# A change to a kernel

A Trainium2 kernel in Tile for eight cores. Each change is traced through the code before it is run; then its result is given, and at the end why.

## The inputs

From the reference program:

~~~python
D_MODEL = 2048
BATCH = 1
SEQ = 512
DEPTH = 1
D_MIX = D_MODEL
SSD_WIDTH = D_MIX // 2
ATT_WIDTH = D_MIX - SSD_WIDTH
SSD_HEAD_DIM = 64
SSD_HEADS = SSD_WIDTH // SSD_HEAD_DIM
SSD_GROUPS = 2
SSD_STATE = 128
SSD_CHUNK = 128
CONV_WIDTH = 4
CONV_CH = SSD_WIDTH + 2 * SSD_GROUPS * SSD_STATE
ATT_HEAD_DIM = 64
ATT_HEADS = ATT_WIDTH // ATT_HEAD_DIM
ATT_KV_HEADS = 4
ATT_GROUP = ATT_HEADS // ATT_KV_HEADS
KV_WIDTH = ATT_KV_HEADS * ATT_HEAD_DIM
CMP_BLOCK = 32
CMP_STRIDE = 16
CMP_HIDDEN = 256
SEL_BLOCK = 64
N_SELECT = 16
WINDOW = 512
Q_BLOCK = 128
N_BRANCH = 3
ROPE_THETA = 500000.0
ROPE_DIM = ATT_HEAD_DIM // 4
D_FF = -((-8 * D_MODEL) // (3 * 256)) * 256
NORM_EPS = 1e-6
NEG_INF = -1e30
FORCE_SCORE = 1e4
IN_WIDTHS = (SSD_WIDTH, CONV_CH, SSD_HEADS, ATT_WIDTH, KV_WIDTH, KV_WIDTH, KV_WIDTH, KV_WIDTH, KV_WIDTH, KV_WIDTH, ATT_HEADS * N_BRANCH)
D_IN = sum(IN_WIDTHS)
kernel_name = 'hymba_ssd_nsa_hybrid_block'
_drawn_inputs = setup_float32
def setup_float32(seed: int = 0) -> dict:
    key = jax.random.key(0)
    k = jax.random.split(key, 24)
    f32 = jnp.float32
    L = DEPTH
    def dense(kk, shape, fan_in):
        return jax.random.normal(kk, shape, f32) * fan_in ** -0.5
    def gain(kk, shape):
        return 1.0 + 0.05 * jax.random.normal(kk, shape, f32)
    dt = jnp.exp(jax.random.uniform(k[5], (L, SSD_HEADS), f32, math.log(1e-3), math.log(1e-1)))
    return {
        'x': jax.random.normal(k[0], (BATCH, SEQ, D_MODEL), f32),
        'attn_norm_w': gain(k[1], (L, D_MODEL)),
        'w_in': dense(k[2], (L, D_MODEL, D_IN), D_MODEL),
        'conv_w': dense(k[3], (L, CONV_WIDTH, CONV_CH), CONV_WIDTH),
        'conv_b': 0.01 * jax.random.normal(k[4], (L, CONV_CH), f32),
        'dt_bias': dt + jnp.log(-jnp.expm1(-dt)),
        'a_log': jnp.log(jax.random.uniform(k[6], (L, SSD_HEADS), f32, 1.0, 16.0)),
        'd_skip': 1.0 + 0.1 * jax.random.normal(k[7], (L, SSD_HEADS), f32),
        'ssd_norm_w': gain(k[8], (L, SSD_WIDTH)),
        'cmp_w1_k': dense(k[9], (L, CMP_BLOCK * ATT_HEAD_DIM, CMP_HIDDEN), CMP_BLOCK * ATT_HEAD_DIM),
        'cmp_w2_k': dense(k[10], (L, CMP_HIDDEN, ATT_HEAD_DIM), CMP_HIDDEN),
        'cmp_w1_v': dense(k[11], (L, CMP_BLOCK * ATT_HEAD_DIM, CMP_HIDDEN), CMP_BLOCK * ATT_HEAD_DIM),
        'cmp_w2_v': dense(k[12], (L, CMP_HIDDEN, ATT_HEAD_DIM), CMP_HIDDEN),
        'cmp_pe_k': 0.1 * jax.random.normal(k[13], (L, CMP_BLOCK, ATT_HEAD_DIM), f32),
        'cmp_pe_v': 0.1 * jax.random.normal(k[14], (L, CMP_BLOCK, ATT_HEAD_DIM), f32),
        'w_out': dense(k[15], (L, D_MIX, D_MODEL), D_MIX),
        'ffn_norm_w': gain(k[16], (L, D_MODEL)),
        'w_gate': dense(k[17], (L, D_MODEL, D_FF), D_MODEL),
        'w_up': dense(k[18], (L, D_MODEL, D_FF), D_MODEL),
        'w_down': dense(k[19], (L, D_FF, D_MODEL), D_FF),
        'final_norm_w': gain(k[20], (D_MODEL,)),
    }
def setup_float32(seed=0):
    import zlib
    import numpy as np
    out = dict(_drawn_inputs(seed))
    spreads = {}
    factors = {'conv_b': 6.661, 'cmp_pe_k': 33.153, 'cmp_pe_v': 3.48}
    for name, (base, spread) in spreads.items():
        noise = np.random.default_rng([zlib.crc32(name.encode()), seed]).standard_normal(out[name].shape)
        drawn = base * np.exp(spread * noise) if base else spread * noise
        out[name] = jnp.asarray(drawn.astype(out[name].dtype))
    for name, factor in factors.items():
        out[name] = (out[name] * factor).astype(out[name].dtype)
    return out
def setup_inputs():
    return {k: jnp.asarray(v).astype(jnp.bfloat16) for k, v in setup_float32(0).items()}
~~~

## The kernel

This version passes the check below. Parts that the changes do not touch are left out, as marked.

~~~python
import numpy as np
import ml_dtypes
from concourse import mybir
import concourse.bass as bass
BF = mybir.dt.bfloat16
F32 = mybir.dt.float32
ACT = mybir.ActivationFunctionType
ALU = mybir.AluOpType
AX = mybir.AxisListType
ALL = [list(range(8))]
EIGHT = ("core_a", "core_b", "hbm")
NEG = -float(2.0 ** 99)
EPS = 1e-6
EXPSET = "exp_and_others"
def input_shard_spec():
    return {
        "w_gate": (None, None, EIGHT),
        "w_up": (None, None, EIGHT),
        "w_down": (None, EIGHT, None),
        "w_out": (None, None, EIGHT),
        "dt_bias": (None, EIGHT),
        "a_log": (None, EIGHT),
        "ssd_norm_w": (None, EIGHT),
        "ffn_norm_w": (None, EIGHT),
        "final_norm_w": (EIGHT,),
    }
# ... lines 27 to 63 left out
def kernel(tc, ins, outs):
    nc = tc.nc
    V, S, G, T, SP = nc.vector, nc.scalar, nc.gpsimd, nc.tensor, nc.sync
    E = mybir.EngineType
# ... lines 68 to 74 left out
    with tc.sbuf_pool(name="ar", bufs=1) as arp, tc.sbuf_pool(name="sb", bufs=1) as sb, \
            tc.psum_pool(name="pmm", bufs=3) as pmm, \
            tc.psum_pool(name="pat", bufs=3) as pat, \
            tc.psum_pool(name="psm", bufs=1) as psm, \
            tc.psum_pool(name="pxc", bufs=1) as pxc, \
            tc.manual_schedule(engines={E.PE, E.DVE, E.Activation, E.SP}):
        def big(shape, name):
            return pmm.tile(shape, F32, name=name, tag="mm")
        def att(shape, name):
            return pat.tile(shape, F32, name=name, tag="at")
        smb = psm.tile([128, 2, 512], BF, name="smb")
        turn = [0]
        def med(shape, dt, name):
            s_ = smb[:, turn[0]]
            turn[0] ^= 1
            n = int(np.prod(shape[1:]))
            s_ = s_[:, 0:n] if dt == BF else s_.bitcast(F32)[:, 0:n]
            if len(shape) == 3:
                return s_.rearrange("p (a b) -> p a b", a=shape[1])
            if len(shape) == 4:
                return s_.rearrange("p (a b c) -> p a b c", a=shape[1], b=shape[2])
            return s_
        xcb = pxc.tile([128, 512], F32, name="xcb")
        XOFF = {"stp": 0, "rbp": 0, "vec": 256, "hidk": 320, "hidv": 384, "cpk": 472, "cpv": 256, "acp": 448, "ysq": 456, "hsp": 460, "fsp": 464}
        def xch(shape, dt, name):
            o_ = XOFF[name if name[:3] == "hid" else name[:3]]
            n = int(np.prod(shape[1:]))
            s_ = xcb[:, o_:o_ + n] if dt == F32 else xcb[:, o_:o_ + n // 2].bitcast(BF)
            if len(shape) == 3:
                return s_.rearrange("p (a b) -> p a b", a=shape[1])
            if len(shape) == 4:
                return s_.rearrange("p (a b c) -> p a b c", a=shape[1], b=shape[2])
            return s_
        def run(gen):
            for _ in gen:
                pass
        def weave(*gens):
            live = list(gens)
            while live:
                for x_ in list(live):
                    if next(x_, "end") == "end":
                        live.remove(x_)
        def seq(*gens):
            for x_ in gens:
                yield from x_
        def gate(tile, dep):
            V.tensor_copy(tile, dep)
        def collect(dsts, srcs, pats, key):
            with tc.collective(replica_groups=ALL, shared_outs=list(dsts), sems=len(dsts)) as cc:
                ns = [cc.remote_dma_broadcast_einops(d, s_, remote_sem=sm_, **{key: p_}) for d, s_, p_, sm_ in zip(dsts, srcs, pats, cc.sems)]
                for d, n, sm_ in zip(dsts, ns, cc.sems):
                    cc.wait_inc(sm_, n, acquire=[d])
        def ag(dst, src):
            collect([dst], [src], ["R p f -> S p R f"], "repeat")
        S.preload_act_table_set(EXPSET)
        idt = sb.tile([128, 128], BF, name="idt")
        rowsa = sb.tile([128, 128], BF, name="rowsa")
        V.memset(rowsa[:], 0.0)
        xq = arp.tile([128, 1024], BF, name="xq", offset=82208)
# ... lines 134 to 136 left out
        cf = sb.tile([128, cf_np.shape[1]], F32, name="cf")
        wv = ins["w_in"][0].rearrange("(k p) c -> p k c", p=128)
        wt = {}
        WOFF = {"ksw": (16416, 128), "q": (20512, 128), "bc": (24608, 128), "X": (28704, 128), "dg": (32800, 8), "v": (33056, 128), "kcvc": (37152, 128), "z": (41248, 128)}
        for nm, (o_, w_) in WOFF.items():
            wt[nm] = arp.tile([128, 16, w_], BF, name="w_" + nm, offset=o_)
        def wload(nm, parts):
            c = 0
            for st, n in parts:
                SP.dma_start(out=wt[nm][:, :, c:c + n], in_=wv[:, :, bass.ds(st, n)])
                c += n
                if nm != "ksw":
                    small()
# ... lines 150 to 157 left out
        for nm in "BCX":
            u = arp.tile([128, 515], BF, name="u" + nm, offset=125216 + 3072 + 1056 * "BCX".index(nm))
            V.memset(u[:, 0:3], 0.0)
            upad[nm] = u
        vpad = sb.tile([128, 4, 2, 2, 128], BF, name="vpad")
        vcmp = sb.tile([128, 2, 128], BF, name="vcmp")
        kcmp = sb.tile([128, 2, 31], BF, name="kcmp")
        kpad = sb.tile([128, 2, 2, 512], BF, name="kpad")
        pcz_ = [sb.tile([128, 2, 2, 128], BF, name=f"pcz{i}") for i in range(2)]
        prevp = sb.tile([128, 4, 2, 128], BF, name="prevp")
        xdtp = sb.tile([128, 2, 2, 2, 128], BF, name="xdtp")
        hidk = sb.tile([128, 2, 31], BF, name="hidk")
        hidv = sb.tile([128, 2, 128], BF, name="hidv")
        kcvc = sb.tile([128, 512], BF, name="kcvc")
        ksw = sb.tile([128, 512], BF, name="ksw")
        hO = sb.tile([128, 2, 512], F32, name="hO")
        aT5 = sb.tile([128, 256], BF, name="aT5")
        rows = sb.tile([128, 128], BF, name="rows")
        rows1 = sb.tile([128, 128], BF, name="rows1")
# ... lines 177 to 180 left out
        payA = arp.tile([128, 4, 128], BF, name="payA", offset=84256)
        payB = arp.tile([128, 257], F32, name="payB", offset=85280)
        payBb = payB[:].bitcast(BF)
        junk = arp.tile([128, 1024], BF, name="junk", offset=80160)
# ... lines 185 to 191 left out
        anwf = sb.tile([128, 8], F32, name="anwf")
        V.tensor_copy(anwf[:], p[:, 0:8])
        S.activation(junk[:], xq[:], ACT.Square, accum_out=payB[:, 256:257])
        V.tensor_tensor(out=payA[:], in0=xtp[0], in1=anwf[:, 0:4].unsqueeze(2).broadcast_to([128, 4, 128]), op=ALU.mult)
        V.tensor_tensor(out=payBb[:, 0:512].rearrange("p (k t) -> p k t", k=4), in0=xtp[1], in1=anwf[:, 4:8].unsqueeze(2).broadcast_to([128, 4, 128]), op=ALU.mult)
        xa = arp.tile([128, 8, 512], BF, name="xa", offset=0)
        xb = arp.tile([128, 8, 257], F32, name="xb", offset=8192)
        collect([xa[:], xb[:]], [payA[:].rearrange("p k t -> p (k t)"), payB[:]], ["R p f -> S p R f"] * 2, "repeat")
        xav = xa[:].rearrange("p (t c) f -> p c t f", c=2)
        xbv = xb[:].bitcast(BF).rearrange("p (t c) f -> p c t f", c=2)
        def xTv(c, kk, ts):
            if kk < 4:
                return xav[:, c, ts, kk * 128:kk * 128 + 128]
            return xbv[:, c, ts, (kk - 4) * 128:(kk - 4) * 128 + 128]
        KO = [(c, kk) for kk in range(8) for c in range(2)]
        gate(wt["q"][0:1, 0, 0:1], payBb[0:1, 0:1])
# ... lines 208 to 210 left out
        for nm, src, n in (("cwBC", cwv[:, 1024:1536].rearrange("w (s g c) -> w s g c", s=2, g=2)[:, :, bass.ds(g, 1), :].rearrange("w s o c -> w s (o c)"), 8),
                           ("cbBC", cbv[0, 1024:1536].rearrange("(s g c) -> s g c", s=2, g=2)[:, bass.ds(g, 1), :].rearrange("s o c -> s (o c)"), 2),
                           ("cwX", cwv[:, bass.ds(pid * 128, 128)], 4), ("cbX", cbv[:, bass.ds(pid * 128, 128)], 1),
                           ("pek", ins["cmp_pe_k"][0].rearrange("(t q) d -> t (q d)", q=2), 16), ("pev", ins["cmp_pe_v"][0].rearrange("(t q) d -> t (q d)", q=2), 16),
                           ("snw", ins["ssd_norm_w"][:, :], 1),
                           ("fnw", ins["ffn_norm_w"][0].rearrange("(k p) -> k p", p=128), 2),
# ... lines 217 to 222 left out
        def small(n=1):
            for _ in range(n):
                if smalls:
                    o_, i_ = smalls.pop(0)
                    SP.dma_start(out=o_, in_=i_)
        ubc = sb.tile([128, 256], BF, name="ubc")
        landBC = arp.tile([128, 8, 256], BF, name="landBC", offset=45344)
        cb = sb.tile([128, cb_np.shape[1]], BF, name="cb")
        def C(n, rows=128):
            o, w = off[n]
            return cb[0:rows, o:o + w]
        ones = C("ones")
        dtal = sb.tile([128, 4], BF, name="dtal")
        dskip = sb.tile([128, 1], BF, name="dskip")
        w1 = {}
        w2 = sb.tile([128, 2, 192], BF, name="w2")
        xo = sb.tile([128, 4, 256], BF, name="xo")
        for i, s_ in enumerate("kv"):
            w1[s_] = arp.tile([128, 16, 256], BF, name="w1" + s_, offset=55584 + 8192 * i)
        wo = arp.tile([128, 16, 256], BF, name="wo", offset=71968)
        smalls[2:2] = [(dtal[:, 0:2], ins["dt_bias"][0:1, :].broadcast_to([128, 2])), (dtal[:, 2:4], ins["a_log"][0:1, :].broadcast_to([128, 2]))]
        for h in range(2):
            smalls.append((dskip[64 * h:64 * h + 64, :], ins["d_skip"][0][bass.ds(pid * 2 + h, 1)].rearrange("(a o) -> a o", o=1).broadcast_to([64, 1])))
        wload("q", [(2576 + pid * 128, 128)])
        wload("bc", [(2048 + sel * 256 + g * 128, 128)])
        wload("dg", [(2560 + pid * 2, 2), (5136 + pid * 6, 6)])
        SP.dma_start(out=cb[:], in_=cb_d[:, :])
        small()
        wload("v", [(4368 + kvh * 64, 64), (4880 + kvh * 64, 64)])
        def loads2():
            gate(wt["X"][0:1, 0, 0:1], ubc[0:1, 0:1])
            wload("X", [(1024 + pid * 128, 128)])
            small()
            wload("kcvc", [(3600 + kvh * 64, 64), (3856 + kvh * 64, 64)])
            small()
            for i, s_ in enumerate("kv"):
                SP.dma_start(out=w1[s_][:], in_=ins["cmp_w1_" + s_][0].rearrange("(t d) c -> d t c", d=128))
                for o_ in ((0, 64) if s_ == "k" else (128,)):
                    SP.dma_start(out=w2[:, :, o_:o_ + 64], in_=ins["cmp_w2_" + s_][0].rearrange("(m p) d -> p m d", p=128))
                if s_ == "k":
                    wload("z", [(pid * 128, 128)])
            small(20)
            SP.dma_start(out=wo[:], in_=ins["w_out"][0].rearrange("(k p) c -> p k c", p=128))
            SP.dma_start(out=xo[:], in_=ins["x"][0].rearrange("(t p) d -> p t d", p=128)[:, :, bass.ds(pid * 256, 256)])
        wgu = {}
        GOFF = {("g", 0): (80160, 256), ("u", 0): (88352, 256), ("g", 256): (96544, 384), ("u", 256): (108832, 384)}
        def load_gu(lo):
            for n in "gu":
                o_, w_ = GOFF[n, lo]
                t = wgu[n, lo] = arp.tile([128, 16, w_], BF, name=f"w{n}{lo}", offset=o_)
                for kk in range(2):
                    SP.dma_start(out=t[:, 8 * kk:8 * kk + 8], in_=ins["w_gate" if n == "g" else "w_up"][0].rearrange("(k p) c -> p k c", p=128)[:, 8 * kk:8 * kk + 8, lo:lo + w_])
        def load_gu5():
            wgu[5] = arp.tile([128, 16, 128], BF, name="wgu5", offset=121120)
            gate(wgu[5][0:1, 0, 0:1], H[1]["payt"][:].bitcast(BF)[0:1, 256:257])
            for i, n in enumerate(("w_gate", "w_up")):
                SP.dma_start(out=wgu[5][:, :, 64 * i:64 * i + 64], in_=ins[n][0].rearrange("(k p) c -> p k c", p=128)[:, :, 640:704])
        def rsqrt(dst, src, n, w):
            tmp = sb.tile([128, w], F32, name="rs_tmp", tag="rs_tmp", bufs=2)
            V.tensor_scalar(out=tmp[:], in0=src, scalar1=1.0 / n, scalar2=EPS, op0=ALU.mult, op1=ALU.add)
            G.tensor_tensor(out=dst, in0=tmp[:], in1=mhalf[:, 0:w], op=ALU.pow)
        def rbcast(r, nt, nm):
            p = big([128, 512], "rbp" + nm)
            for t in range(nt):
                T.matmul(p[:, t * 128:t * 128 + 128], lhsT=r[:, t:t + 1].broadcast_to([128, 128]), rhs=identf, start=True, stop=True)
            b = sb.tile([128, nt * 128], F32, name="rb" + nm)
            V.tensor_copy(b[:], p[:, 0:nt * 128])
            return b
        def silu(dst, xh, shape, P=128):
            t = sb.tile(shape, BF, name="th", tag=f"th{shape[1]}", bufs=2)
            S.activation(t[0:P], xh, ACT.Tanh)
            V.scalar_tensor_tensor(out=dst, in0=t[0:P], scalar=1.0, in1=xh, op0=ALU.add, op1=ALU.mult)
        def proj(nm, p, ts):
            for i, (c, kk) in enumerate(KO):
                T.matmul(p, lhsT=wt[nm][:, c * 8 + kk, :], rhs=xTv(c, kk, ts), start=i == 0, stop=i == 15)
                if i % 8 == 7:
                    yield
        def flat(p):
            return p[:].rearrange("p t f -> p (t f)")
        ALLT = slice(0, 4)
        H = [dict(), dict()]
        D0 = {}
        pk = big([128, 4, 128], "pj_ksw")
        run(proj("ksw", pk[:], ALLT))
        sst = sb.tile([128, 4], F32, name="sst")
        xs = xb[:].rearrange("p (t c) f -> p t c f", c=2)
        V.tensor_tensor(out=sst[:], in0=xs[:, :, 0, 256], in1=xs[:, :, 1, 256], op=ALU.add)
        rt = sb.tile([128, 4], F32, name="rt")
        rsqrt(rt[:], sst[:], 2048, 4)
        rb = rbcast(rt, 4, "x")
        V.tensor_tensor(out=ksw[:], in0=flat(pk), in1=rb[:], op=ALU.mult)
        q = sb.tile([128, 512], BF, name="q")
        qr = sb.tile([128, 512], BF, name="qr")
        pq_ = big([128, 4, 128], "pj_q")
        run(proj("q", pq_[:], ALLT))
        V.tensor_tensor(out=q[:], in0=flat(pq_), in1=rb[:], op=ALU.mult)
        pb_ = big([128, 2, 128], "pj_bc")
        run(proj("bc", pb_[:], bass.ds((pt_ % 2) * 2, 2)))
        V.tensor_tensor(out=ubc[:], in0=flat(pb_), in1=rb[:, bass.ds((pv % 2) * 256, 256)], op=ALU.mult)
        ag(landBC[:], ubc[:])
        loads2()
        vecp = xch([128, 128], BF, "vecp1")
        T.transpose(vecp, rows1[:], ident)
        vec1 = sb.tile([128, 16], F32, name="vec1")
        V.tensor_copy(vec1[:], vecp[:, 0:16])
        bcw = vec1[:, 0:8].rearrange("p (w s) -> p s w", s=2)
        convw = {"B": bcw[:, 0], "C": bcw[:, 1], "X": vec1[:, 10:14]}
        hcb = sb.tile([128, 3], F32, name="hcb")
        V.tensor_scalar(out=hcb[:, 0:2], in0=vec1[:, 8:10], scalar1=0.5, scalar2=None, op0=ALU.mult)
        V.tensor_scalar(out=hcb[:, 2:3], in0=vec1[:, 14:15], scalar1=0.5, scalar2=None, op0=ALU.mult)
        dgs = {}
        for nm in "BCX":
            dg = arp.tile([128, 4, 128], BF, name="dg" + nm, offset=125216 + 1024 * "BCX".index(nm))
            for w in range(4):
                if nm == "X":
                    V.tensor_scalar(out=dg[:, w, :], in0=ident, scalar1=convw[nm][:, w:w + 1], scalar2=None, op0=ALU.mult)
                else:
                    S.activation(dg[:, w, :], ident, ACT.Copy, scale=convw[nm][:, w:w + 1])
            dgs[nm] = dg
        V_ = {}
        def vcol(nm):
            return V_["vec"][:, ro[nm][0]:ro[nm][0] + ro[nm][1]]
        def g_vec():
            vecp = xch([128, 128], BF, "vecp")
            T.transpose(vecp, rows[:], ident)
            V_["vec"] = sb.tile([128, 64], F32, name="vec")
            V.tensor_copy(V_["vec"][:], vecp[:, 0:64])
            yield
        tok = sb.tile([128, 4, 8], F32, name="tok")
        def g_dg():
            p = att([128, 4, 8], "dgp")
            for t in range(4):
                for i, (c, kk) in enumerate(KO):
                    T.matmul(p[:, t, :], lhsT=xTv(c, kk, t), rhs=wt["dg"][:, c * 8 + kk, :], start=i == 0, stop=i == 15)
            V.tensor_tensor(out=tok[:], in0=p[:], in1=rt[:].unsqueeze(2).broadcast_to([128, 4, 8]), op=ALU.mult)
            yield
        def g_v():
            for hf in range(2):
                p = att([128, 2, 128], f"vp{hf}")
                for t in range(2):
                    for i, (c, kk) in enumerate(KO):
                        T.matmul(p[:, t, :], lhsT=xTv(c, kk, 2 * hf + t), rhs=wt["v"][:, c * 8 + kk, :], start=i == 0, stop=i == 15)
                        if i % 8 == 7:
                            yield
                ts = slice(2 * hf, 2 * hf + 2)
                for b in range(2):
                    V.tensor_tensor(out=vpad[:, ts, b, 0, 0:64], in0=p[:, :, 64 * b:64 + 64 * b], in1=rt[:, ts].unsqueeze(2).broadcast_to([128, 2, 64]), op=ALU.mult)
                G.tensor_copy(vpad[:, ts, :, 1, 64:128], vpad[:, ts, :, 0, 0:64])
            yield
        def g_X(hf):
            c0 = 256 * hf
            p = big([128, 2, 128], f"pj_X{hf}")
            for i, (c, kk) in enumerate(KO):
                T.matmul(p[:], lhsT=wt["X"][:, c * 8 + kk, :], rhs=xTv(c, kk, slice(2 * hf, 2 * hf + 2)), start=i == 0, stop=i == 15)
                if i % 8 == 7:
                    yield
            V.tensor_tensor(out=upad["X"][:, 3 + c0:259 + c0], in0=flat(p), in1=rb[:, c0:c0 + 256], op=ALU.mult)
            yield
        def g_z():
            p = big([128, 4, 128], "pj_z")
            yield from proj("z", p[:], ALLT)
            zh = sb.tile([128, 512], BF, name="zh", tag="xh", bufs=2)
            V.scalar_tensor_tensor(out=zh[:], in0=flat(p), scalar=0.5, in1=rb[:], op0=ALU.mult, op1=ALU.mult)
            yield
            zs = sb.tile([128, 512], BF, name="zs")
            silu(zs[:], zh[:], [128, 512])
            D0["zs"] = zs
        cX = sb.tile([128, 512], BF, name="cX")
        D0["cX"] = cX
        def g_conv(nm, c0=0, n=512):
            if nm != "X":
                D0["c" + nm] = sb.tile([128, 512], BF, name=f"c{nm}")
            p = big([128, 512], f"cv{nm}{c0}")
            for w in range(4):
                T.matmul(p[:, 0:n], lhsT=dgs[nm][:, w, :], rhs=upad[nm][:, c0 + w:c0 + w + n], start=w == 0, stop=w == 3)
            yield
            hb = hcb[:, "BCX".index(nm):"BCX".index(nm) + 1]
            th = sb.tile([128, 512], BF, name="th", tag="th512", bufs=2)
            S.activation(th[:, 0:n], p[:, 0:n], ACT.Tanh, scale=0.5, bias=hb)
            xh = sb.tile([128, 512], BF, name="xh", tag="xh", bufs=2)
            V.tensor_scalar(out=xh[:, 0:n], in0=p[:, 0:n], scalar1=0.5, scalar2=hb, op0=ALU.mult, op1=ALU.add)
            yield
            V.scalar_tensor_tensor(out=D0["c" + nm][:, c0:c0 + n], in0=th[:, 0:n], scalar=1.0, in1=xh[:, 0:n], op0=ALU.add, op1=ALU.mult)
            yield
        dt = sb.tile([128, 4, 2], F32, name="dt")
        adt = sb.tile([128, 4, 2], F32, name="adt")
        gates = sb.tile([128, 4, 6], F32, name="gates")
        dskf = sb.tile([128, 1], F32, name="dskf")
        dtf = sb.tile([128, 4], F32, name="dtf")
        aex = sb.tile([128, 2], F32, name="aex")
        def dtg():
            V.tensor_copy(dtf[:], dtal[:])
            dtx = sb.tile([128, 4, 2], F32, name="dtx")
            V.tensor_tensor(out=dtx[:], in0=tok[:, :, 0:2], in1=dtf[:, 0:2].unsqueeze(1).broadcast_to([128, 4, 2]), op=ALU.add)
            dab = sb.tile([128, 4, 2], F32, name="dab")
            V.scalar_tensor_tensor(out=dab[:], in0=dtx[:], scalar=-1.0, in1=dtx[:], op0=ALU.mult, op1=ALU.max)
            S.activation(gates[:], tok[:, :, 2:8], ACT.Tanh, scale=0.5)
            S.activation(aex[:], dtf[:, 2:4], ACT.Exp)
            S.activation(dab[:], dab[:], ACT.Exp, scale=-1.0)
            S.activation(dab[:], dab[:], ACT.Ln, bias=1.0)
            S.preload_act_table_set(EXPSET)
            V.tensor_scalar(out=gates[:], in0=gates[:], scalar1=1.0, scalar2=0.5, op0=ALU.add, op1=ALU.mult)
            D0["dt"] = dtx, dab
        def dtg2():
            dtx, dab = D0["dt"]
            V.scalar_tensor_tensor(out=dt[:], in0=dtx[:], scalar=0.0, in1=dab[:], op0=ALU.max, op1=ALU.add)
            V.scalar_tensor_tensor(out=adt[:], in0=dt[:], scalar=-1.0, in1=aex[:].unsqueeze(1).broadcast_to([128, 4, 2]), op0=ALU.mult, op1=ALU.mult)
        st_prev = [None]
        def g_ssd(hf):
            c0 = 256 * hf
            BT, CT, XT = (D0["c" + n][:, c0:c0 + 256] for n in "BCX")
            ad, d_ = adt[:, 2 * hf:2 * hf + 2, :], dt[:, 2 * hf:2 * hf + 2, :]
            acp = xch([128, 2, 2], F32, f"acp{hf}")
            T.matmul(acp, lhsT=upper, rhs=ad, start=True, stop=True)
            ap = att([128, 2, 2, 128], f"abc{hf}")
            for h in range(2):
                for c in range(2):
                    T.matmul(ap[:, h, c, :], lhsT=ad[:, c, h:h + 1].broadcast_to([128, 128]), rhs=upper, start=h + c == 0, stop=False, skip_group_check=True)
            yield
            nega = sb.tile([128, 2, 2], F32, name=f"nega{hf}")
            V.tensor_scalar(out=nega[:], in0=acp[:], scalar1=-1.0, scalar2=None, op0=ALU.mult)
            ea = sb.tile([128, 2, 256], BF, name=f"ea{hf}", tag="s1k", bufs=5)
            S.activation(ea[:], ap[:].rearrange("p h c l -> p h (c l)"), ACT.Exp)
            decs = sb.tile([128, 2, 2], F32, name=f"decs{hf}")
            cdec = sb.tile([128, 2, 2], F32, name=f"cdec{hf}")
            last = ap[:, :, :, 127].rearrange("p h c -> p c h")
            V.tensor_tensor(out=decs[:], in0=last, in1=nega[:], op=ALU.add)
            V.tensor_copy(cdec[:], last)
            p = pmm.tile([128, 2, 2, 128], BF, name=f"bxt{hf}", tag="mm")
            for c in range(2):
                T.transpose(p[:, 0, c, :], BT[:, c * 128:c * 128 + 128], ident)
                T.transpose(p[:, 1, c, :], XT[:, c * 128:c * 128 + 128], ident)
            yield
            S.activation(decs[:], decs[:], ACT.Exp)
            S.activation(cdec[:], cdec[:], ACT.Exp)
            for h in range(2):
                for c in range(2):
                    T.matmul(ap[:, h, c, :], lhsT=ident, rhs=C("mkq"), start=False, stop=True, skip_group_check=True)
            btok = sb.tile([128, 2, 128], BF, name=f"btok{hf}", tag="btok")
            S.copy(btok[:], p[:, 0])
            xd_ = xdtp[:, hf]
            xdec = sb.tile([128, 2, 2, 64], BF, name=f"xdec{hf}", tag="xdec")
            for h in range(2):
                V.tensor_tensor(out=xd_[:, :, h, 64 * h:64 * h + 64], in0=p[:, 1, :, 64 * h:64 * h + 64], in1=d_[:, :, h:h + 1].broadcast_to([128, 2, 64]), op=ALU.mult)
            yield
            de = sb.tile([128, 2, 2, 128], BF, name=f"de{hf}", tag="s1k", bufs=5)
            for h in range(2):
                for c in range(2):
                    S.activation(de[:, h, c, :], ap[:, h, c, :], ACT.Exp, bias=nega[:, c, h:h + 1])
            for h in range(2):
                V.tensor_tensor(out=xdec[:, :, h, :], in0=xd_[:, :, h, 64 * h:64 * h + 64], in1=decs[:, :, h:h + 1].broadcast_to([128, 2, 64]), op=ALU.mult)
            cbp = big([128, 256], f"cbp{hf}")
            for c in range(2):
                sl = slice(c * 128, c * 128 + 128)
                T.matmul(cbp[:, sl], lhsT=BT[:, sl], rhs=CT[:, sl], start=True, stop=True)
            yield
            mt = sb.tile([128, 2, 256], BF, name=f"mt{hf}", tag="s1k", bufs=5)
            cx = sb.tile([128, 2, 256], BF, name=f"cx{hf}", tag="s1k", bufs=5)
            G.tensor_tensor(out=cx[:], in0=CT.unsqueeze(1).broadcast_to([128, 2, 256]), in1=ea[:], op=ALU.mult)
            nst = 2 if hf == 0 else 1
            stp = big([128, 2, 2, 64], f"stp{hf}")
            for c in range(nst):
                T.matmul(stp[:, c], lhsT=btok[:, c, :], rhs=xdec[:, c], start=True, stop=True)
            yield
            V.tensor_tensor(out=mt[:], in0=cbp[:].unsqueeze(1).broadcast_to([128, 2, 256]), in1=de[:].rearrange("p h c l -> p h (c l)"), op=ALU.mult)
            for c in range(nst):
                ci = 2 * hf + c
                st = sb.tile([128, 2, 64], F32, name=f"st{ci}")
                if ci == 0:
                    V.tensor_copy(st[:], stp[:, 0])
                else:
                    for h in range(2):
                        V.scalar_tensor_tensor(out=st[:, h, :], in0=st_prev[0][:, h, :], scalar=cdec[:, c, h:h + 1], in1=stp[:, c, h, :], op0=ALU.mult, op1=ALU.add)
                for h in range(2):
                    G.tensor_copy(prevp[:, ci + 1, h, 64 * h:64 * h + 64], st[:, h])
                st_prev[0] = st
            yield
            yp = att([128, 256], f"yp{hf}")
            for c in range(2):
                ci = 2 * hf + c
                sl = slice(c * 128, c * 128 + 128)
                for h in range(2):
                    T.matmul(yp[:, sl], lhsT=xd_[:, c, h, :], rhs=mt[:, h, sl], start=h == 0, stop=ci == 0 and h == 1)
                if ci:
                    for h in range(2):
                        T.matmul(yp[:, sl], lhsT=prevp[:, ci, h, :], rhs=cx[:, h, sl], start=False, stop=h == 1)
            yield
            if hf == 0:
                V.tensor_copy(dskf[:], dskip[:])
            ysk = sb.tile([128, 256], F32, name=f"ysk{hf}", tag="ysk")
            V.scalar_tensor_tensor(out=ysk[:], in0=XT, scalar=dskf[:, 0:1], in1=yp[:], op0=ALU.mult, op1=ALU.add)
            H[hf]["ysk"] = ysk
        def g_pay(hf):
            c0 = 256 * hf
            ysk = H[hf]["ysk"]
            payt = sb.tile([128, 258], F32, name=f"pay{hf}", tag="pay", bufs=2)
            H[hf]["payt"] = payt
            yz = sb.tile([128, 256], F32, name=f"yz{hf}", tag="s1k", bufs=5)
            V.tensor_tensor(out=yz[:], in0=ysk[:], in1=D0["zs"][:, c0:c0 + 256], op=ALU.mult)
            S.activation(payt[:].bitcast(BF)[:, 0:256], yz[:], ACT.Copy, scale=vcol("snw"))
            sq = sb.tile([128, 256], BF, name=f"sq{hf}", tag="sq")
            S.activation(sq[:], yz[:], ACT.Square)
            yield
            p = xch([128, 2], F32, f"ysq{hf}")
            for t in range(2):
                T.matmul(p[:, t:t + 1], lhsT=sq[:, t * 128:t * 128 + 128], rhs=ones[:, 0:1], start=True, stop=True)
            V.tensor_copy(payt[:, 256:258], p)
            yield
        def rope(keep, p, dsts):
            a = sb.tile([128, 512], BF, name="ra", tag="ra")
            b = sb.tile([128, 512], BF, name="rbb", tag="rbb")
            V.tensor_tensor(out=b[:], in0=keep[:], in1=C("cos"), op=ALU.mult)
            V.tensor_tensor(out=a[:], in0=p[:], in1=C("sin"), op=ALU.mult)
            for lo, hi, dst in dsts:
                V.tensor_tensor(out=dst, in0=a[lo:hi], in1=b[lo:hi], op=ALU.add)
        def g_qrope():
            p = att([128, 512], "rpq")
            T.matmul(p[:], lhsT=C("swap"), rhs=q[:], start=True, stop=True)
            yield
            rope(q, p, [(0, 128, qr[:])])
            yield
        def g_krope():
            p = att([128, 512], "rpk")
            T.matmul(p[:], lhsT=C("swap"), rhs=ksw[:], start=True, stop=True)
            yield
            rope(ksw, p, [(0, 64, kpad[0:64, 0, 0, :]), (64, 128, kpad[64:128, 1, 1, :])])
            S.copy(kpad[64:128, 1, 0, :], kpad[0:64, 0, 0, :])
            S.copy(kpad[0:64, 0, 1, :], kpad[64:128, 1, 1, :])
            yield
        def g_kcvc():
            p = big([128, 4, 128], "pj_kcvc")
            yield from proj("kcvc", p[:], ALLT)
            V.tensor_tensor(out=kcvc[:], in0=flat(p), in1=rb[:], op=ALU.mult)
            yield
        kps = {}
        def g_cmp():
            for i, s_ in enumerate("kv"):
                kp = kps[s_] = sb.tile([128, 16, 32], BF, name=f"kp{s_}")
                b = 64 * i
                for par in range(2):
                    for h_ in range(2):
                        src = kcvc[b:b + 64, 16 * h_:16 * h_ + 496].rearrange("p (i t q) -> p q t i", t=8, q=2)[:, par]
                        (G.tensor_copy if par != i else S.copy)(kp[64 * par:64 * par + 64, 8 * h_:8 * h_ + 8, 0:31], src)
                G.tensor_copy(kp[:, :, 31], vcol("pe" + s_))
            yield
            def mm(s_):
                p = hp[s_] = xch([128, 2, 32], F32, f"hid{s_}")
                for m in range(2):
                    for t in range(16):
                        T.matmul(p[:, m, :], lhsT=w1[s_][:, t, m * 128:m * 128 + 128], rhs=kps[s_][:, t, :], start=t == 0, stop=t == 15)
            def act(s_):
                p = hp[s_]
                pb = sb.tile([128, 2], F32, name=f"pb{s_}")
                V.tensor_copy(pb[:], p[:, :, 31])
                hh = sb.tile([128, 2, 31], BF, name=f"hh{s_}")
                for m in range(2):
                    V.tensor_scalar(out=hh[:, m, :], in0=p[:, m, 0:31], scalar1=pb[:, m:m + 1], scalar2=0.5, op0=ALU.add, op1=ALU.mult)
                th = sb.tile([128, 2, 31], BF, name=f"hth{s_}")
                S.activation(th[:], hh[:], ACT.Tanh)
                V.scalar_tensor_tensor(out=(hidk if s_ == "k" else hidv)[:, :, 0:31], in0=th[:], scalar=1.0, in1=hh[:], op0=ALU.add, op1=ALU.mult)
            def w2mm(s_):
                p = hp[s_] = xch([128, 32 if s_ == "k" else 64], F32, f"cp{s_}")
                for m in range(2):
                    if s_ == "k":
                        T.matmul(p[:, 0:31], lhsT=w2[:, m, 0:128], rhs=hidk[:, m, :], start=m == 0, stop=m == 1)
                    else:
                        T.matmul(p[:], lhsT=hidv[:, m, :], rhs=w2[:, m, 128:192], start=m == 0, stop=m == 1)
            hp = {}
            yield
            mm("k")
            yield
            act("k")
            yield
            mm("v")
            w2mm("k")
            p = hp["k"]
            for h in range(2):
                S.copy(kcmp[64 * h:64 * h + 64, h, :], p[64 * h:64 * h + 64, 0:31])
            yield
            act("v")
            yield
            w2mm("v")
            for h in range(2):
                S.copy(vcmp[:, h, 64 * h:64 * h + 64], hp["v"])
            yield
        def at_score(hf, h, b, qi):
            c0 = 256 * hf
            mx = sb.tile([128, 2], F32, name="mx", tag="mx", bufs=8)
            nm = sb.tile([128, 2], F32, name="nm", tag="nm", bufs=8)
            sm = sb.tile([128, 2], F32, name="sm", tag="sm", bufs=8)
            if b == 0:
                nk = 15 if hf == 0 else 31
                ps_ = att([128, 2, 32], f"sc{hf}{h}")
                for a in range(2):
                    p = ps_[:, a, 0:nk]
# ... lines 618 to 622 left out
                P = (ps_, nk)
            else:
                n = (2 * hf + qi + 1) * 128
                p = att([128, n], f"s{hf}{h}{b}{qi}")
                T.matmul(p[:], lhsT=qr[:, c0 + qi * 128:c0 + qi * 128 + 128], rhs=kpad[:, h, b - 1, 0:n], start=True, stop=False)
                T.matmul(p[:, n - 128:n], lhsT=ident, rhs=C("mqk"), start=False, stop=True)
                V.reduce_max(mx[:, 0:1], p[:], axis=AX.X)
                V.tensor_scalar(out=nm[:, 0:1], in0=mx[:, 0:1], scalar1=-0.125, scalar2=None, op0=ALU.mult)
                P = p
            H[hf][h, b, qi] = (P, sm, nm)
        def at_exp(hf, h, b, qi):
            P, sm, nm = H[hf][h, b, qi]
            if b == 0:
                ps_, nk = P
                for a in range(2):
                    S.activation(pcz_[hf][:, h, a, 0:nk], ps_[:, a, 0:nk], ACT.Exp, scale=0.125, bias=nm[:, a:a + 1], accum_out=sm[:, a:a + 1])
            else:
                n = (2 * hf + qi + 1) * 128
                p, P = P, sb.tile([128, 512], BF, name="pq", tag="pq", bufs=6)
                S.activation(P[:, 0:n], p[:], ACT.Exp, scale=0.125, bias=nm[:, 0:1], accum_out=sm[:, 0:1])
            H[hf][h, b, qi] = (P, sm)
        def at_scale(hf, h, b, qi):
            P, sm = H[hf][h, b, qi]
            co = sb.tile([128, 2], F32, name="co", tag="co", bufs=8)
            if b == 0:
# ... lines 648 to 651 left out
                nk = P[1]
                V.tensor_tensor(out=pcz_[hf][:, h, :, 0:nk], in0=pcz_[hf][:, h, :, 0:nk], in1=co[:].unsqueeze(2).broadcast_to([128, 2, nk]), op=ALU.mult)
            else:
                n = (2 * hf + qi + 1) * 128
                V.reciprocal(co[:, 0:1], sm[:, 0:1])
                G.tensor_scalar(out=P[:, 0:n], in0=P[:, 0:n], scalar1=co[:, 0:1], scalar2=gates[:, 2 * hf + qi, 3 * h + b:3 * h + b + 1], op0=ALU.mult, op1=ALU.mult)
        def at_trans(hf, h, b, qi):
            P, sm = H[hf][h, b, qi]
            nb = 2 if b == 0 else 2 * hf + qi + 1
            tp = med([128, nb, 128], BF, f"tp{hf}{h}{b}{qi}")
            for a in range(nb):
                T.transpose(tp[:, a, :], pcz_[hf][:, h, a, :] if b == 0 else P[:, a * 128:a * 128 + 128], ident)
            pT = sb.tile([128, 4, 128], BF, name="pT", tag="pT", bufs=4)
            S.copy(pT[:, 0:nb], tp)
            H[hf][h, b, qi] = (pT, nb)
        def at_value(hf, h, b, qi, first, last):
            if first:
                D0["oT"] = big([128, 2, 256], "oT")
            oT = D0["oT"][:, hf]
            pT, nb = H[hf][h, b, qi]
            for ki in range(nb):
                if b == 0:
                    T.matmul(oT[:, ki * 128:ki * 128 + 128], lhsT=vcmp[:, h, :], rhs=pT[:, ki, :], start=False, stop=last and ki == nb - 1, skip_group_check=True)
                else:
                    T.matmul(oT[:, qi * 128:qi * 128 + 128], lhsT=vpad[:, ki, b - 1, h, :], rhs=pT[:, ki, :], start=first and ki == 0, stop=False, skip_group_check=True)
        NC = [(h, b, qi) for h in range(2) for b in (1, 2) for qi in range(2)]
        CM = [(0, 0, 0), (1, 0, 0)]
        N1 = [(1, u) for u in NC]
        UNITS = [(0, u) for u in NC] + N1[:2] + [(0, u) for u in CM] + [None] * 7 + N1[2:] + [(1, u) for u in CM]
        def g_att():
            n = len(UNITS)
            def on(f, i, *a):
                if 0 <= i < n and UNITS[i]:
                    f(UNITS[i][0], *UNITS[i][1], *a)
            for i in range(n + 7):
                on(at_trans, i - 5)
                on(at_value, i - 7, i == 7, i == n + 6)
                on(at_exp, i - 1)
                on(at_scale, i - 3)
                on(at_score, i)
                yield
        def mixsend(hf):
            payt = H[hf]["payt"]
            V.tensor_copy(payt[:].bitcast(BF)[:, 256:512], D0["oT"][:, hf])
            H[hf]["mixA"] = arp.tile([128, 8, 258], F32, name=f"mixA{hf}", offset=24608 + 8256 * hf)
            ag(H[hf]["mixA"][:], payt[:])
        def g_wout(hf):
            c0 = hf * 256
            mixAt = H[hf]["mixA"]
            mixA = mixAt[:].bitcast(BF)
            ys = sb.tile([128, 2], F32, name=f"ys{hf}")
            V.reduce_sum(ys[:], mixAt[:, :, 256:258].rearrange("p r t -> p t r"), axis=AX.X)
            ry = sb.tile([128, 2], F32, name=f"ry{hf}")
            rsqrt(ry[:], ys[:], 1024, 2)
            p1 = big([128, 2, 256], f"hp1{hf}")
            for m in range(2):
                for k in range(8):
                    T.matmul(p1[:, m, :], lhsT=wo[:, k, m * 128:m * 128 + 128], rhs=mixA[:, k, 0:256], start=k == 0, stop=k == 7)
                    if k % 4 == 3:
                        yield
            rby = rbcast(ry, 2, f"y{hf}")
            hs = hO[:, :, c0:c0 + 256]
            V.tensor_tensor(out=hs, in0=p1[:], in1=rby[:].unsqueeze(1).broadcast_to([128, 2, 256]), op=ALU.mult)
            yield
            p2 = big([128, 2, 256], f"hp2{hf}")
            for m in range(2):
                for t in range(2):
                    T.matmul(p2[:, m, t * 128:t * 128 + 128], lhsT=xo[:, 2 * hf + t, m * 128:m * 128 + 128], rhs=ident, start=m == 0 and t == 0, stop=False, skip_group_check=True)
                for k in range(8):
                    T.matmul(p2[:, m, :], lhsT=wo[:, 8 + k, m * 128:m * 128 + 128], rhs=mixA[:, k, 256:512], start=False, stop=k == 7, skip_group_check=True)
                    if k % 4 == 3:
                        yield
            V.tensor_tensor(out=hs, in0=p2[:], in1=hs, op=ALU.add)
            yield
            pay2t = sb.tile([128, 258], F32, name=f"payh{hf}", tag="pay", bufs=2)
            H[hf]["pay2t"] = pay2t
            pay2 = pay2t[:].bitcast(BF)
            hsq = sb.tile([128, 2, 256], BF, name=f"hsq{hf}", tag="s1k", bufs=5)
            S.activation(hsq[:], hs, ACT.Square)
            for m in range(2):
                V.tensor_scalar(out=pay2[:, m * 256:m * 256 + 256], in0=hO[:, m, c0:c0 + 256], scalar1=vcol("fnw")[:, m:m + 1], scalar2=None, op0=ALU.mult)
            yield
            p = xch([128, 2], F32, f"hsp{hf}")
            for t in range(2):
                for m in range(2):
                    T.matmul(p[:, t:t + 1], lhsT=hsq[:, m, t * 128:t * 128 + 128], rhs=ones[:, 0:1], start=m == 0, stop=m == 1)
            V.tensor_copy(pay2t[:, 256:258], p)
            vAt = arp.tile([128, 8, 258], F32, name=f"vA{hf}", offset=41120 + 8256 * hf)
            ag(vAt[:], pay2t[:])
            H[hf]["vA"] = vAt
            yield
        def g_gu(hf, js):
            D = H[hf]
# ... lines 745 to 747 left out
            for j in js:
                w = 128 if j < 5 else 64
                p = big([128, 2, 256], f"gu{hf}{j}")
                if j < 5:
                    lo = 0 if j < 2 else 256
# ... lines 753 to 764 left out
                if "rbv" not in D:
                    vs_ = sb.tile([128, 2], F32, name=f"vs{hf}")
                    V.reduce_sum(vs_[:], vAt[:, :, 256:258].rearrange("p r t -> p t r"), axis=AX.X)
                    rv = sb.tile([128, 2], F32, name=f"rv{hf}")
# ... lines 769 to 771 left out
                gu_ = sb.tile([128, 2, 256], BF, name="gu_", tag="s1k", bufs=5)
# ... lines 773 to 775 left out
                sg = sb.tile([128, 256], BF, name="sg", tag="sg", bufs=2)
                silu(sg[0:w], gh[0:w], [128, 256], w)
                a = aT5 if j == 5 else arp.tile([128, 256], BF, name=f"aT{hf}{j}", offset=125216 + 512 * j)
                V.tensor_tensor(out=a[0:w], in0=sg[0:w], in1=ur[0:w], op=ALU.mult)
                aT.append(a)
        out = outs[0][0]
        PCS = [(0, 128), (128, 128), (256, 128), (384, 64), (448, 64)]
        F = {}
        def g_down(pc):
# ... lines 785 to 787 left out
            stg = arp.tile([128, 16, n], BF, name=f"stg{pc}", offset=57632 + 4096 * (pc % 2))
            mp = 512 // n
            for m2 in range(0, 16 // mp, 2):
                ps = [att([128, mp, n], f"dn{pc}_{m2}"), big([128, mp, n], f"dn{pc}_{m2 + 1}")]
                for js in (range(5), (5,)):
                    for i in range(2):
# ... lines 794 to 798 left out
                V.tensor_copy(stg[:, m2 * mp + mp:m2 * mp + 2 * mp, :], ps[1][:])
                yield
            rcv = arp.tile([128, 8, 2, n], BF, name=f"rcv{pc}", offset=65824 + 4096 * (pc % 2))
            collect([rcv[:]], [stg[:]], ["R p (S m) t -> S p R m t"], "rearrange")
            F[pc] = rcv
        def g_fin1(pc):
            t0, n = PCS[pc]
            rcv = F[pc]
            p = att([128, 2, n], f"rd{pc}")
            for r in range(8):
                T.matmul(p[:], lhsT=ident, rhs=rcv[:, r], start=r == 0, stop=r == 7)
            yield
            hfin = arp.tile([128, 2, 128], F32, name=f"hfin{pc}", offset=125216 + 2560)
            fsq = arp.tile([128, 2, 128], BF, name=f"fsq{pc}", offset=125216 + 4096)
            hfw = arp.tile([128, 2, 128], BF, name=f"hfw{pc}", offset=125216 + 3584)
            V.tensor_tensor(out=hfin[:, :, 0:n], in0=p[:], in1=hO[:, :, t0:t0 + n], op=ALU.add)
            S.activation(fsq[:, :, 0:n], hfin[:, :, 0:n], ACT.Square)
            V.tensor_tensor(out=hfw[:, :, 0:n], in0=hfin[:, :, 0:n], in1=vcol("lnw").unsqueeze(2).broadcast_to([128, 2, n]), op=ALU.mult)
            yield
            payt = arp.tile([128, 129], F32, name=f"payf{pc}", offset=125216 + 4608 + 544 * (pc % 2))
            pay = payt[:].bitcast(BF)
            p = med([128, 256], BF, f"ftp{pc}")
            for m in range(2):
                T.transpose(p[0:n, m * 128:m * 128 + 128], hfw[:, m, 0:n], ident)
            p2 = xch([128, 1], F32, f"fsp{pc}")
            for m in range(2):
                T.matmul(p2[0:n], lhsT=fsq[:, m, 0:n], rhs=ones[:, 0:1], start=m == 0, stop=m == 1)
            V.tensor_copy(pay[0:n, 0:256], p[0:n])
            V.tensor_copy(payt[0:n, 128:129], p2[0:n])
            fat = arp.tile([128, 8, 129], F32, name=f"fa{pc}", offset=24608 + 4160 * (pc % 2))
            ag(fat[0:n], payt[0:n])
            F[pc] = fat
            yield
        def g_fin2(pc):
            t0, n = PCS[pc]
            fat = F[pc]
            fa = fat[:].bitcast(BF)
            fs = sb.tile([128, 1], F32, name=f"fs{pc}")
            V.reduce_sum(fs[0:n], fat[0:n, :, 128:129].rearrange("p r t -> p t r"), axis=AX.X)
            tmp = sb.tile([128, 1], F32, name=f"ft{pc}")
            V.tensor_scalar(out=tmp[0:n], in0=fs[0:n], scalar1=1.0 / 2048, scalar2=EPS, op0=ALU.mult, op1=ALU.add)
            rf = sb.tile([128, 1], F32, name=f"rf{pc}")
            G.tensor_tensor(out=rf[0:n], in0=tmp[0:n], in1=mhalf[0:n, 0:1], op=ALU.pow)
            fin = arp.tile([128, 8, 256], BF, name=f"fin{pc}", offset=32928 + 4096 * (pc % 2))
            V.tensor_scalar(out=fin[0:n], in0=fa[0:n, :, 0:256], scalar1=rf[0:n, 0:1], scalar2=None, op0=ALU.mult)
            SP.dma_start(out=out[t0:t0 + n, :], in_=fin[0:n].rearrange("p r f -> p (r f)"))
            yield
        def idle(n):
            for _ in range(n):
                yield
        def take(gen, n):
            for _ in range(n):
                if next(gen, "end") == "end":
                    return
                yield
        run(g_dg())
        dtg()
        load_gu(0)
        load_gu(256)
        weave(g_v(), seq(g_krope(), g_qrope()))
        for nm in "BC":
            V.tensor_copy(upad[nm][:, 3:515].rearrange("p (a b) -> p a b", a=2), landBC[:, bass.ds((pv // 4) * 4 + (2 if nm == "C" else 0), 2), :])
        dtg2()
        A = g_att()
        M = seq(g_X(0), g_kcvc(), g_z())
        B = seq(idle(3), g_conv("X", 0, 256), g_ssd(0), g_pay(0))
        BC = seq(g_conv("B"), g_conv("C"))
        Cc = seq(idle(3), g_vec(), idle(2), g_cmp())
        weave(M, Cc, take(A, 19), BC, B)
        mixsend(0)
        B = seq(g_X(1), g_conv("X", 256, 256), g_ssd(1), g_pay(1))
        weave(take(A, 6), take(B, 6))
        run(g_wout(0))
        weave(A, B)
        mixsend(1)
        load_gu5()
        wd = arp.tile([128, 6, 2048], BF, name="wd", offset=0)
        V.memset(wd[64:128, 5, :], 0.0)
        for k in range(5):
            SP.dma_start(out=wd[:, k, :], in_=ins["w_down"][0][k * 128:k * 128 + 128, :])
        SP.dma_start(out=wd[0:64, 5, :], in_=ins["w_down"][0][640:704, :])
        run(g_gu(0, range(0, 2)))
        run(g_gu(0, range(2, 4)))
        weave(g_gu(0, range(4, 6)), g_wout(1))
        run(g_down(0))
        run(g_down(1))
        run(g_gu(1, range(0, 1)))
        weave(g_gu(1, range(1, 2)), g_fin1(0))
        weave(g_gu(1, range(2, 3)), g_fin1(1))
        weave(g_gu(1, range(3, 4)), g_fin2(0))
        weave(g_gu(1, range(4, 6)), g_fin2(1))
        run(g_down(2))
        run(g_down(3))
        run(g_fin1(2))
        run(g_down(4))
        run(g_fin2(2))
        run(g_fin1(3))
        run(g_fin1(4))
        run(g_fin2(3))
        run(g_fin2(4))
~~~

## The check

Each version is built for the chip and then run in the instruction-level simulator with its race detector on. The run must end, and the outputs must be finite and agree with the reference within bounds. A version can fail by a data race, a semaphore race, a deadlock, NaN or inf, wrong values, a read of memory that it has not written, or a refusal by the build. The simulator fills memory that was never written with NaN and refuses most reads of bytes that still belong to an earlier tile. Tile gives a tile its slot at its first write; tiles of one tag take their slots in the order in which the code first writes them, while other ready work may be reordered; a deadlock over slots is found when the kernel is built. The race detector takes semaphore waits and drains, with what follows from them, as order. Queue order serves between TensorE's matmuls and transposes, except in the row-tile case below; on another engine it does not order a compute instruction's write after an earlier compute instruction's read, whatever the distance. It also counts as data races, when nothing orders them, two engines on one PSUM bank and 32-partition quadrant, reads included; two matmuls from different row tiles of one tiling mode into one bank and quadrant; and two Pool instructions in which different Q7 cores both read or both write the same 16 partitions, the cores being counted from each operand's start partition. A wait on an engine's compute instruction covers its earlier compute instructions. Most reads of SBUF or PSUM bytes last written under another tensor's name are refused, padding included.

## Change 1, to the kernel above

~~~diff
--- before.py
+++ after.py
@@ -292,10 +292,10 @@
             t = sb.tile(shape, BF, name="th", tag=f"th{shape[1]}", bufs=2)
             S.activation(t[0:P], xh, ACT.Tanh)
             V.scalar_tensor_tensor(out=dst, in0=t[0:P], scalar=1.0, in1=xh, op0=ALU.add, op1=ALU.mult)
-        def proj(nm, p, ts):
+        def proj(nm, p, ts, n=8):
             for i, (c, kk) in enumerate(KO):
                 T.matmul(p, lhsT=wt[nm][:, c * 8 + kk, :], rhs=xTv(c, kk, ts), start=i == 0, stop=i == 15)
-                if i % 8 == 7:
+                if i % n == n - 1:
                     yield
         def flat(p):
             return p[:].rearrange("p t f -> p (t f)")
@@ -380,12 +380,15 @@
             yield
         def g_z():
             p = big([128, 4, 128], "pj_z")
-            yield from proj("z", p[:], ALLT)
+            yield from proj("z", p[:], ALLT, 4)
             zh = sb.tile([128, 512], BF, name="zh", tag="xh", bufs=2)
             V.scalar_tensor_tensor(out=zh[:], in0=flat(p), scalar=0.5, in1=rb[:], op0=ALU.mult, op1=ALU.mult)
             yield
             zs = sb.tile([128, 512], BF, name="zs")
-            silu(zs[:], zh[:], [128, 512])
+            zt = sb.tile([128, 512], BF, name="zt", tag="th512", bufs=2)
+            S.activation(zt[:], zh[:], ACT.Tanh)
+            G.tensor_tensor(out=zs[:], in0=zt[:], in1=zh[:], op=ALU.mult)
+            G.tensor_tensor(out=zs[:], in0=zs[:], in1=zh[:], op=ALU.add)
             D0["zs"] = zs
         cX = sb.tile([128, 512], BF, name="cX")
         D0["cX"] = cX
@@ -470,7 +473,7 @@
                 for c in range(2):
                     S.activation(de[:, h, c, :], ap[:, h, c, :], ACT.Exp, bias=nega[:, c, h:h + 1])
             for h in range(2):
-                V.tensor_tensor(out=xdec[:, :, h, :], in0=xd_[:, :, h, 64 * h:64 * h + 64], in1=decs[:, :, h:h + 1].broadcast_to([128, 2, 64]), op=ALU.mult)
+                G.tensor_tensor(out=xdec[:, :, h, :], in0=xd_[:, :, h, 64 * h:64 * h + 64], in1=decs[:, :, h:h + 1].broadcast_to([128, 2, 64]), op=ALU.mult)
             cbp = big([128, 256], f"cbp{hf}")
             for c in range(2):
                 sl = slice(c * 128, c * 128 + 128)
@@ -480,7 +483,7 @@
             cx = sb.tile([128, 2, 256], BF, name=f"cx{hf}", tag="s1k", bufs=5)
             G.tensor_tensor(out=cx[:], in0=CT.unsqueeze(1).broadcast_to([128, 2, 256]), in1=ea[:], op=ALU.mult)
             nst = 2 if hf == 0 else 1
-            stp = big([128, 2, 2, 64], f"stp{hf}")
+            stp = att([128, 2, 2, 64], f"stp{hf}")
             for c in range(nst):
                 T.matmul(stp[:, c], lhsT=btok[:, c, :], rhs=xdec[:, c], start=True, stop=True)
             yield
@@ -864,12 +867,12 @@
         B = seq(idle(3), g_conv("X", 0, 256), g_ssd(0), g_pay(0))
         BC = seq(g_conv("B"), g_conv("C"))
         Cc = seq(idle(3), g_vec(), idle(2), g_cmp())
-        weave(M, Cc, take(A, 19), BC, B)
+        weave(M, Cc, BC, B, take(A, 19))
         mixsend(0)
         B = seq(g_X(1), g_conv("X", 256, 256), g_ssd(1), g_pay(1))
-        weave(take(A, 6), take(B, 6))
+        weave(take(B, 9), take(A, 8))
         run(g_wout(0))
-        weave(A, B)
+        weave(B, A)
         mixsend(1)
         load_gu5()
         wd = arp.tile([128, 6, 2048], BF, name="wd", offset=0)
~~~

### Trace

1. The hunks, in order:
   - `proj` gains `n=8`, which sets how often it yields.
   - `g_z` calls `proj` with 4, so `pj_z` (tag `mm`) spans more trips. Its silu becomes one ScalarE Tanh into `zt` (tag `th512`) and two Pool ops into `zs`.
   - `xdec` moves from V to G.
   - `stp{hf}` moves from tag `mm` to tag `at`.
   - In the first weave, A goes last. In the second, B goes first with 9 steps and A takes 8. In the third, B precedes A.

2. `proj`. With n=8 it yields at i=7 and 15, as before. With n=4 it yields at 3, 7, 11, 15. Flags `start=i == 0, stop=i == 15` are untouched, and `pj_z` has a bank of its own, so work placed between its matmuls cannot clear its bits. Closed.

3. Trips of the first weave.
   - M: `pj_X0` trips 0-1, copy in 2; `kcvc` 3-4, copy in 5; `pj_z` 6-9, `zh` in 10, silu in 11.
   - BC: `cvB` 0, read in 1; `cvC` 3, read in 4.
   - B: three idle trips; `cvX0` 3, read in 4, product in 5; `g_ssd(0)` steps one to eight in trips 6-13; `g_pay` starts in 13.
   - Cc: vec in 3, `g_cmp` from 6, `mm("k")` 8, act 9, `kcmp` copies 10, `vcmp` 12.
   - A: iteration j in trip j.

4. Does tag `mm`, three buffers, run out? Trip 3 holds kcvc, cvC, cvX0: three. Trip 7 holds `pj_z`, `bxt0`, then `oT` (first at i=7): three. `bxt0` is last read in trip 8, by `S.copy(btok[:], p[:, 0])` and the V multiplies. Trip 9 takes `cbp0` beside `pj_z` and `oT`: three. Trip 10 reads `pj_z` into `zh` first, and `stp0` no longer asks for an `mm` slot. `cbp0` is read in 11. Never four, and every freeing read precedes the next request in program order.

5. Tag `at`, three buffers. `abc0` is written in trip 6 and last read in trip 9 by the `de` activations. Each A iteration runs `on(at_exp, i - 1)` before `on(at_score, i)`, so one score tile lives at a time. In trip 6: s5 live, `abc0` taken, exp(5) frees, s6 taken. In trips 7 and 8, two are live. In trip 9, `de` frees `abc0` before A. In trip 10, `stp0` joins s9; exp(9) frees, unit 10 takes one. `stp0` is read in 11, `yp0` is taken in 12 and read in 13. At most two. Slots come from free ones, so a long-lived `abc0` does not block the others.

6. Is anything read before its generator sets it, now that A is last? Unit 10 (`CM`) scores in trip 10, after Cc wrote `kcmp` that trip. Its value is iteration 17, after `vcmp`. `g_pay(0)` reads `D0["zs"]` in trip 13; M sets it in 11. `g_conv("X",0,256)` in trip 3 follows the `upad["X"]` copy of trip 2. `g_ssd(0)` takes `D0["cB"]` and `D0["cC"]` in trip 6; they were completed in trips 2 and 5. All set.

7. `zs`. The old formula is (t+1)·zh; the new one is t·zh + zh, equal but for a bf16 rounding of t·zh. For t near -1 the error is about 2^-9 of |zh|, the size `zt`'s own bf16 rounding already gives. All operands are SBUF bf16 `[128, 512]`, which Pool may touch. `zt` is wholly written by ScalarE before it is read.

8. Does the in-place second Pool op race? It reads `zs` that the first wrote and writes the same addresses. Both start at partition 0 over 128 partitions, so core k serves the same 16 partitions in each, and Tile tracks the RAW and WAW on `zs`. The Trainium skill's warning concerns partitions a different core wrote. `yz` on V reads `zs` through a tracked dependency. No race.

9. Slots around `zs`. `th512` has two buffers: thB, thC, thX0, zt, thX1. `xh` is alike, with `zh` fourth. The fifth user of each waits for an older reader on V, or at latest for the Pool ops, which need only `zt` and `zh`. No circle.

10. `xdec` on G: `xd_` bf16 SBUF, `decs` fp32 SBUF broadcast along the last dim, output bf16. No PSUM operand, so Pool is allowed; `[128, 2, 64]` is an ordinary pattern. `decs` is exponentiated on ScalarE in step three, `xd_` written on V in step three; both waits are Tile's. The one-buffer tag `xdec` makes the hf=1 write wait for the `stp0` matmuls. PE's `stp` matmul waits for Pool, whose inputs are earlier. Pool also runs `cx` and attention scaling, whose inputs come from earlier score and exp work. The operands are full-height, so the cores agree.

11. `stp` in `at`: `[128,2,2,64]` fp32 is 1 KiB, one bank. The c=1 `start` clears bits but leaves c=0 data, and each is a single matmul. V reads after, in step six.

12. UNITS holds 8+2+2+7+6+2 = 27, so A has 34 iterations: 19, then 8 (19-26), then 7. `mixsend(0)` needs unit 11's value, at iteration 18: met. Second weave, B's nine trips: X1 in 0-2, conv in 3-5, ssd steps one to three in 6-8. `abc1` is taken in trip 6 beside s24, and s26 remains live with it across `g_wout(0)`, which takes no `at` tile: two live.

13. `mm` across `g_wout(0)`: `bxt1` is read in trip 8, so only `oT` remains. `hp1` plus `rbpy0` plus `oT` is three; both are read before `hp2`. In `s1k` (five), `ea1` stays while `hsq0` is made; then de1, cx1, mt1, yz1. At most five even if `hsq0` were still live with ea1, de1, cx1, mt1, and `ea1` depends only on `cx1`. `pay` order stays pay0, payh0, pay1, payh1.

14. Arena: `mixA0`, 24608 to 32864, covers `w_X` (28704-32800), which `g_X(1)` reads after `mixsend(0)`. The gather waits for those PE reads, which sit in B trips 0-1, ahead of `g_wout(0)`, and need nothing from the gather. `hO`, `vA` and the `dg` tiles keep their order, as conv X1 still ends before `g_wout(0)`.

15. `xcb`: `acp1` (448-452) is read in trip 7, before `hsp0` (460) in `g_wout(0)`; columns are disjoint and groups whole within a step. Third weave: B has six trips, A seven, no new scores; `stp1` and `yp1` fit, and `pay1` exists before `mixsend(1)`. The bodies of `_consts`, `at_scale`, `at_score`, `g_down`, `g_gu` are partly left out and unjudged.

16. No fault was met. The riskiest new access is `abc1` held across `g_wout(0)` with `stp` in its tag; it closes because `g_wout` asks for no `at` slots and exp(26) needs only an earlier score. The forecast is a pass.

Verdict before the run: it passes the check (chance of passing: 86 in 100).

### Result

The version passed the check.

## Why change 1 passed

A near version deadlocked:

~~~text
concourse.bass_interp.DeadlockException: Deadlock detected!
Tile rbpy0_1247 (needed by I-1248, InstMatmult from kernel.py::287) is waiting for a slot of tag 'mm' of pool 'pmm' (bufs=3); all of that tag's slots are held by cbp1_1221, hp10_1230, oT_730.
If the tiles on a line above must be live at the same time, raise bufs= for their tag or give some of them another tag.
Core 0, ins I-1249, InstMatmult from kernel.py::287 deadlocked waiting for instruction I-1248, InstMatmult from kernel.py::287 to start in instruction I-1249
Core 0, ins I-1251, InstTensorCopy from kernel.py::289 deadlocked waiting for instruction I-1249, InstMatmult from kernel.py::287 to complete in instruction I-1251
[cut]
~~~

From that version to this one:

~~~diff
--- before.py
+++ after.py
@@ -871,5 +871,5 @@
         mixsend(0)
         B = seq(g_X(1), g_conv("X", 256, 256), g_ssd(1), g_pay(1))
-        weave(take(B, 10), take(A, 8))
+        weave(take(B, 9), take(A, 8))
         run(g_wout(0))
         weave(B, A)
~~~

The place that decides is tag `mm` (three buffers) during `run(g_wout(0))`. `oT` holds one slot from iteration 7 until `mixsend(1)`. `g_wout(0)` takes `hp10` and then, through `rbcast`, `rbpy0`. `hp10` is read only by the multiply that also needs `rby`, so it cannot free its slot before `rbpy0` gets one. No further `mm` tile may be held there.

`weave(take(B, 9), take(A, 8))` keeps that so. B's trips 0-2 are `g_X(1)`, 3-5 the convolution, and 6-8 `g_ssd(1)` steps one to three. `bxt1` is taken in trip 7 and last read in trip 8, so only `oT` remains.

With `take(B, 10)` step four also runs and writes `cbp1`. Its reader, the `mt` multiply, stands in step six, which the code places after `run(g_wout(0))`. The message names exactly that: `rbpy0_1247` waits while `cbp1_1221, hp10_1230, oT_730` hold all three slots.

The message shows the wait for a slot; the rule that a tag's tiles are first written in code order comes from the check's text. In tag `s1k`, `mt1` is first written after `hsq0`, which needs `rby`, so the `mt` multiply cannot run ahead and free `cbp1`. The kernel before the change stopped B at six trips, before `g_ssd(1)`.

On a chip. No chip run of this version is shown, and a pass in the simulator leaves that open.

The trace in hindsight. The forecast was right. Steps 12 and 13 decided it: the nine trips end at `g_ssd(1)` step three, `bxt1` is already read, and `hp1`, `rbpy0` and `oT` make three. Recounted: 27 units, 34 iterations split 19, 8 and 7; B's remaining six trips; `mixA0` from 24608 to 32864. Step 16 ranked `abc1` in tag `at` as the riskiest access; the near version's run shows the narrow margin in `mm`, which step 13 had closed. The pass settles, in the simulator, the Pool `zs` and `xdec` operations and the `zs` rounding of step 7. Step 15 left the partly unprinted bodies unjudged.

To carry over. When a change moves how many generator steps run before a block that is run whole, list the tiles of each tag still unread at that cut and add the block's own simultaneous requests. One more step can leave a tile whose reader comes only after the block.
